# A change to a kernel

A Trainium2 kernel in raw Bass. Each change is traced through the code before it is run; then its result is given, and at the end why.

## The inputs

From the reference program:

~~~python
D_MODEL = 1024
BATCH = 1
SEQ = 512
DEPTH = 1
N_META = 16
HEAD_DIM = 64
SB_HEADS = D_MODEL // (2 * HEAD_DIM)
RW_HEADS = D_MODEL // (2 * HEAD_DIM)
SB_WIDTH = SB_HEADS * HEAD_DIM
RW_WIDTH = RW_HEADS * HEAD_DIM
DECAY_LORA = 64
AAA_LORA = 64
GATE_LORA = 128
RW_SHIFT_WIDTH = 3 * RW_WIDTH + DECAY_LORA + AAA_LORA + GATE_LORA
P_IN = 3 * SB_WIDTH + RW_SHIFT_WIDTH + 2 * D_MODEL
D_FF = -(-8 * D_MODEL // (3 * 256)) * 256
Q_BLOCK = 128
RMS_EPS = 1e-6
GN_EPS = 64e-5
kernel_name = 'hybrid_stickbreak_rwkv7_block'
_drawn_inputs = setup_inputs
def setup_inputs(seed: int = 0) -> dict:
    key = jax.random.key(seed)
    ks = jax.random.split(key, 26)
    nrm = lambda k, shape, s: jax.random.normal(k, shape, jnp.float32) * s
    L = DEPTH
    return {
        'x': nrm(ks[0], (BATCH, SEQ, D_MODEL), 1.0),
        'meta_tokens': nrm(ks[1], (N_META, D_MODEL), 1.0),
        'norm_mix_pre': 1.0 + nrm(ks[2], (L, D_MODEL), 0.05),
        'norm_mix_post': 1.0 + nrm(ks[3], (L, D_MODEL), 0.05),
        'w_in': nrm(ks[4], (L, D_MODEL, P_IN), D_MODEL ** -0.5),
        'rw_shift_mu': jax.random.uniform(ks[5], (L, RW_SHIFT_WIDTH), jnp.float32),
        'rw_decay_up': nrm(ks[6], (L, DECAY_LORA, RW_WIDTH), 0.5 * DECAY_LORA ** -0.5),
        'rw_decay_base': jax.random.uniform(ks[7], (L, RW_WIDTH), jnp.float32, -6.0, -1.0),
        'rw_aaa_up': nrm(ks[8], (L, AAA_LORA, RW_WIDTH), AAA_LORA ** -0.5),
        'rw_aaa_base': nrm(ks[9], (L, RW_WIDTH), 0.1),
        'rw_gate_up': nrm(ks[10], (L, GATE_LORA, RW_WIDTH), GATE_LORA ** -0.5),
        'rw_k_k': 0.85 + nrm(ks[11], (L, RW_WIDTH), 0.1),
        'rw_k_a': 1.0 + nrm(ks[12], (L, RW_WIDTH), 0.1),
        'rw_r_k': nrm(ks[13], (L, RW_HEADS, HEAD_DIM), 0.1),
        'rw_ln_gain': 1.0 + nrm(ks[14], (L, RW_WIDTH), 0.05),
        'rw_ln_bias': nrm(ks[15], (L, RW_WIDTH), 0.02),
        'w_branch_sb': nrm(ks[16], (L, SB_WIDTH, D_MODEL), SB_WIDTH ** -0.5),
        'w_branch_rw': nrm(ks[17], (L, RW_WIDTH, D_MODEL), RW_WIDTH ** -0.5),
        'w_out': nrm(ks[18], (L, D_MODEL, D_MODEL), D_MODEL ** -0.5),
        'norm_ffn_pre': 1.0 + nrm(ks[19], (L, D_MODEL), 0.05),
        'norm_ffn_post': 1.0 + nrm(ks[20], (L, D_MODEL), 0.05),
        'w_ffn_gate': nrm(ks[21], (L, D_MODEL, D_FF), D_MODEL ** -0.5),
        'w_ffn_up': nrm(ks[22], (L, D_MODEL, D_FF), D_MODEL ** -0.5),
        'w_ffn_down': nrm(ks[23], (L, D_FF, D_MODEL), D_FF ** -0.5),
    }
def setup_inputs(seed=0):
    import zlib
    import numpy as np
    out = dict(_drawn_inputs(seed))
    spreads = {}
    factors = {'rw_decay_up': 5.002, 'rw_aaa_base': 2.815, 'rw_ln_bias': 5.548}
    for name, (base, spread) in spreads.items():
        noise = np.random.default_rng([zlib.crc32(name.encode()), seed]).standard_normal(out[name].shape)
        drawn = base * np.exp(spread * noise) if base else spread * noise
        out[name] = __import__('jax').numpy.asarray(drawn.astype(out[name].dtype))
    for name, factor in factors.items():
        out[name] = (out[name] * factor).astype(out[name].dtype)
    return out
~~~

## The kernel

This version passes the check below. Parts that the changes do not touch are left out, as marked.

~~~python
from contextlib import ExitStack
import concourse.bass as bass
from concourse import mybir
F32 = mybir.dt.float32
F32R = mybir.dt.float32r
U8 = mybir.dt.uint8
ALU = mybir.AluOpType
ACT = mybir.ActivationFunctionType
P = 128
D = 1024
SEQ = 512
META = 16
T = META + SEQ
HALF = T // 2
KT = D // P
HD = 64
PAIRS = 4
C = 64
PAD = C - META
NC_ = 1 + SEQ // C
TP = NC_ * C
LEVELS = 6
DFF = 2816
FT = DFF // P
QB = SEQ // P
# ... lines 26 to 34 left out
K_ID, K_TRI, K_CTRI, K_BLK, K_LT, K_LE, K_IST, K_RST = 0, 128, 256, 384, 512, 576, 640, 704
NK = K_RST + T
NB = LEVELS * C
# ... lines 38 to 40 left out
ORDER = [("xwa", XWA, 0), ("xg", XG, 0)]
# ... lines 42 to 44 left out
N_IN = len(ORDER)
AHEAD = 3
MERGE = []
for _j in range(KT + AHEAD):
    if _j >= AHEAD:
        MERGE += [("branch", _j - AHEAD)]
    if _j < KT:
        MERGE += [("gate_sb", _j), ("gate_rw", _j)]
U_MIX = N_IN
U_OUT = U_MIX + 3 * KT
U_FFN = U_OUT + KT
U_DOWN = U_FFN + 2 * FT
N_UNITS = U_DOWN + FT
N_FFN_LOOP = 2 * FT // RAW
assert U_FFN % SPL == 0 and 2 * FT % RAW == 0 and RAW % SPL == 0
PREP_PE = ["decay", "aaa", "norm"]
# ... lines 61 to 76 stand in the diff
             "E1": ([], ["exp1"], [], []), "E0": ([], ["exp0"], [], []),
             "L1": ([], ["ln1"], ["max1"], []), "L0": ([], ["ln0"], ["max0"], []),
             "H1": ([], [], ["hi1", "lo1"], []), "H0": ([], [], ["hi0", "lo0"], []),
             **{f"C{_j}": ([f"C{_j}"], [], [f"s{_j}"], []) for _j in range(5)},
             "V1": ([], ["w1"], [], []), "V0": ([], ["w0", "wm"], [], []),
             "O": (["O"], ["o"], [], [])}
ITEMS = {"inv": INV_ITEMS, "seq": SEQ_ITEMS, "att": ATT_ITEMS}
# ... lines 84 to 92 left out
OUT_ORDER = (3, 0, 1, 2)
DOWN_ORDER = (2, 3, 0, 1)
# ... lines 95 to 103 left out
TAIL_FFN = ["silu", "act", "hi", "lo"]
TAIL_2_ACT = tail_steps([["sq_a", "sq_b", "root"]])
TAIL_2 = tail_steps([["gain_a", "mean_a", "gain_b", "rec", "res_a", "res_b"]])
FFN_AT = len(TAIL_1)
# ... lines 108 to 110 left out
def mixing_order():
    heads = 2 * PAIRS
    att = [("att", 0, f"Q{j}") for j in range(5)]
    for h in range(heads):
        for s in ("M", "E1", "O-", "E0", "L1", "L0", "H1", "Q0", "H0", "C3", "Q1", "C2", "Q2", "C1", "Q3", "V1",
                  "C0", "Q4", "C4", "V0"):
            if s == "O-":
                att += [("att", h - 1, "O")] if h else []
            elif s[0] == "Q":
                att += [("att", h + 1, s)] if h + 1 < heads else []
# ... lines 121 to 148 stand in the diff
def upto(steps, kind, n, step):
    return steps.index((kind, n, step)) + 1
def build(nc, x, meta, w_in, w_sb, w_rw, w_out, w_g, w_u, w_d, decay_up, aaa_up, gate_up,
          vecs, g_mix_pre, g_mix_post, g_ffn_pre, g_ffn_post, kf, kb, out):
    with ExitStack() as ctx:
        def sem(name):
            return ctx.enter_context(nc.semaphore(name))
# ... lines 156 to 158 left out
        def sb(name, shape, dt=F32):
            size = 1
            for n in shape[1:]:
                size *= n
            size *= 1 if dt == U8 else 4
            t = nc.alloc_sbuf_tensor_at(name, shape, dt, offset=cursor[0])
            cursor[0] += (size + 31) // 32 * 32
            assert cursor[0] <= end, (name, cursor[0], end)
            return t
# ... lines 168 to 173 left out
        bytes_ = sb("byte_masks", [P, NB], U8)
# ... lines 175 to 177 left out
        ident = consts[:, K_ID:K_ID + P]
        blk = consts[:, K_BLK:K_BLK + P]
        st_lt = consts[:, K_LT:K_LT + C]
        st_id = consts[:, K_IST:K_IST + C]
        st_le = consts[:, K_LE:K_LE + C]
# ... lines 183 to 191 left out
        qT = sb("qT", [P, PAIRS, SEQ])
        kv_at = cursor[0]
        kT = sb("kT", [P, PAIRS, T])
        vtok = sb("v_tok", [P, QB, 512])
        vmeta = sb("v_meta", [META, 512])
        ar = sb("a_r", [P, 2, PAIRS, TP])
        bk_at = cursor[0]
        bt = sb("b_t", [P, PAIRS, TP])
        kt = sb("k_t", [P, PAIRS, TP])
        vv = sb("v_t", [P, PAIRS, TP])
        sg = sb("sig_xg", [P, T])
        bonus = sb("bonus", [P, PAIRS, SEQ])
        pc = sb("p_chunk", [P, PAIRS, NC_])
# ... lines 205 to 230 left out
        cursor[0] = max(cursor[0], norm_end)
        vrow = sb("vec_rows", [NVEC, P])
        lora = sb("lora", [P, 512])
# ... lines 234 to 246 stand in the diff
        sp_ = sb("softplus", [P, NS])
        cursor[0] = sp_at
        sp_lo = sb("softplus_lo", [P, NS], F32R)
# ... lines 250 to 252 left out
        mg_hi = sb("merged_hi", [P, KT, SEQ], F32R)
        mg_lo = sb("merged_lo", [P, KT, SEQ], F32R)
        sig_t = [sb(f"sig_t{i}", [P, SEQ]) for i in range(2 * AHEAD)]
# ... lines 256 to 267 left out
        def at(offset, name, shape, dt=F32):
# ... lines 269 to 280 left out
        act_lo = sb("act_lo", [P, FT, SEQ], F32R)
        assert cursor[0] <= mix_at + 32768
        ztok2 = [at(act_at + 4096 * b, f"z_out{b}", [P, D]) for b in range(QB)]
        zsq = [sb(f"z_sq{i}", [P, 512]) for i in range(2 * QB)]
        assert cursor[0] <= act_at + (FT - HELD) * SEQ * 4
        psum = ctx.enter_context(nc.psum_tensor("psum", [P, 8, 512], F32))
        def bank(b, n=512):
            return psum[:, b, 0:n]
        def both(b):
# ... lines 290 to 295 stand in the diff
        gain_in = sem("gain_in")
        vec_in = sem("vec_in")
        const_in = sem("const_in")
# ... lines 299 to 315 left out
        in_out = sem("in_out")
# ... lines 317 to 326 left out
        mix_pe, mix_act, mix_dve, mix_pool = (sem(f"mix_{e}") for e in ("pe", "act", "dve", "pool"))
# ... lines 328 to 388 left out
        def products(u, w0, outs, xh, xl, kts, last=False):
# ... lines 390 to 392 left out
            for i, k in enumerate(kts):
                for w, xs in ((hi, xh), (hi, xl), (lo, xh)):
                    for o, (c0, c1) in outs:
                        mm = nc.tensor.matmul(o, w[:, (w0 + i) * P:(w0 + i + 1) * P], xs[:, k, c0:c1],
                                              start=(n == 0), stop=(n == total - 1))
                    n += 1
            return mm
        WIDTH = [SEQ - P * j for j in range(QB)] + [SEQ]
# ... lines 401 to 409 stand in the diff
            return slice(h * C, (h + 1) * C)
        def y_of(p):
            return ar[:, 0, p, C:TP]
        @block.sync
        def _(sp):
            sp.dma_start(xb[4][0:META, :], meta).then_inc(x_in[4], 16)
            sp.dma_start(xb[0][:], x[0:P, :]).then_inc(x_in[0], 16)
            sp.dma_start(g_row[:], g_mix_pre.to_broadcast([P, D])).then_inc(gain_in, 16)
            sp.dma_start(ident, kf[:, K_ID:K_ID + P]).then_inc(ident_in, 16)
# ... lines 419 to 423 left out
            for dst, src in ((masks_f[:], kb), (consts[:, K_TRI:NK], kf[:, K_TRI:NK]), (lora[0:64, :], decay_up),
                             (lora[64:P, :], aaa_up), (gup[:], gate_up)):
# ... lines 426 to 432 stand in the diff
                        sp.dma_start(grows[:, i, :], g.to_broadcast([P, D])).then_inc(rows_in, 16)
                    for b in OUT_ORDER:
                        sp.dma_start(resid[:, b, :], x[b * P:(b + 1) * P, :]).then_inc(resid_in, 16)
            with sp.Fori(0, N_FFN_LOOP) as i:
                for s in range(RAW):
                    sp.wait_ge(w_split, i * RAW + (U_FFN + s - RAW + 1))
# ... lines 439 to 453 left out
        def _(pool):
# ... lines 455 to 487 left out
            for t in zs:
                g.memset(t[:, OFF[4]:NS], 0.0).then_inc(mix_zero, 1)
            pool.wait_ge(mix_zero, N_ZERO)
            steps = 0
            for kind, n, item in MIXING:
                if any((kind, n, s) in MIX_POOL for s in ITEMS[kind][item][3]) and steps:
                    pool.wait_ge(mix_pool, steps)
                steps += sum((kind, n, s) in MIX_POOL for s in ITEMS[kind][item][3])
# ... lines 496 to 511 stand in the diff
                    pool.wait_ge(mix_act, upto(MIX_ACT, "att", h, f"z{j}"))
                    d = zs[h % 2][:, OFF[j]:OFF[j] + P]
                    g.affine_select(out=d, in_=d, compare_op=ALU.is_gt, fill=HIDDEN, base=0,
                                    pattern=[[1, P]], channel_multiplier=-1).then_inc(mix_pool, 1)
            pool.wait_ge(osb_h, 1)
            g.tensor_sub(osb_lo[:], qT[:], osb_hi[:].bitcast(F32)).then_inc(osb_l, 1)
            for item, r in LATE:
# ... lines 519 to 533 left out
        def _(act):
# ... lines 535 to 566 left out
            for u, (kind, f, p) in enumerate(ORDER):
# ... lines 568 to 616 left out
                if 19 <= u < 23:
                    act.wait_ge(v_tp, u - 18)
                    o = u - 19
                    s_.activation(vtok[:, :, P * o:P * o + P], quads(4, P), ACT.Copy).then_inc(v_out, 1)
                    s_.activation(vmeta[:, P * o:P * o + P], psum[0:META, 5, 0:P], ACT.Copy).then_inc(v_out, 1)
            act.wait_ge(mix_zero, N_ZERO)
# ... lines 623 to 644 stand in the diff
                    if s[0] == "Q":
# ... lines 646 to 652 stand in the diff
                        part = sp_[:, PART[int(s[1])]]
                        s_.activation(part, part, ACT.Exp).then_inc(mix_act, 1)
                    if s[0] == "L":
                        act.wait_ge(mix_act, upto(MIX_ACT, "att", h, f"exp{s[1]}"))
                        part = sp_[:, PART[int(s[1])]]
                        s_.activation(part, part, ACT.Ln, bias=1.0).then_inc(mix_act, 1)
                    if s == "V1":
                        act.wait_ge(mix_dve, upto(MIX_DVE, "att", h, "s2"))
                        w = z_h[:, OFF[2]:OFF[4]]
                        s_.activation(w, w, ACT.Exp).then_inc(mix_act, 1)
                    if s == "V0":
                        act.wait_ge(mix_dve, upto(MIX_DVE, "att", h, "s0"))
                        w = z_h[:, 0:OFF[2]]
                        s_.activation(w, w, ACT.Exp).then_inc(mix_act, 1)
                        act.wait_ge(mix_dve, upto(MIX_DVE, "att", h, "s4"))
                        w = z_h[0:META, OFF[4]:NS]
# ... lines 669 to 675 stand in the diff
                    act.wait_ge(mix_act, len(MIX_ACT))
                    act.wait_ge(mix_pool, len(MIX_POOL))
                    act.wait_ge(mix_pe, len(MIX_PE))
                    act.wait_ge(eps_ok, 2)
                    s_.activation(osb_hi[:], qT[:], ACT.Copy).then_inc(osb_h, 1)
# ... lines 681 to 779 left out
        def _(dve):
# ... lines 781 to 818 left out
            for u, (kind, f, p) in enumerate(ORDER):
# ... lines 820 to 851 left out
                if q in range(PAIRS) and step == 2:
# ... lines 853 to 863 left out
                    v_.tensor_scalar(kmod[:], a_gate[:], vcol[:, V_KA + q:V_KA + q + 1],
                                     vcol[:, NVEC + q:NVEC + q + 1], ALU.mult, ALU.add).then_inc(prep_dve, 1)
                    dve.wait_ge(prep_dve, after(PREP_DVE, q, "k_a"))
                    v_.tensor_mul(kmod[:], kmod[:], kp[q % 2][:]).then_inc(prep_dve, 1)
                    dve.wait_ge(prep_dve, after(PREP_DVE, q, "kmod"))
                    v_.scalar_tensor_tensor(rkp[:], rp[q % 2][:], vcol[:, V_RK + q:V_RK + q + 1], kmod[:],
# ... lines 870 to 907 stand in the diff
                    if h:
                        dve.wait_ge(mix_pe, upto(MIX_PE, "att", h - 1, "C4"))
                    for i in (1, 0):
                        v_.tensor_scalar(sp_[:, PART[i]], zs[h % 2][:, PART[i]], BIG_Z, None,
                                         ALU.min).then_inc(mix_dve, 1)
                if kind == "att" and s[0] == "L":
                    dve.wait_ge(mix_act, upto(MIX_ACT, "att", h, f"ln{s[1]}"))
# ... lines 915 to 922 left out
                if kind == "att" and s[0] == "C":
                    j = int(s[1])
                    rows = META if j == 4 else P
# ... lines 926 to 1049 left out
        def _(pe):
# ... lines 1051 to 1068 left out
            for u, (kind, f, p) in enumerate(ORDER):
# ... lines 1070 to 1082 left out
                if q in range(PAIRS) and step == 0:
# ... lines 1084 to 1086 left out
                    for i, (c0, c1) in enumerate(hv):
                        mm = t_.matmul(bank(4 + i, HALF), lora[0:64, q * P:q * P + P], twx[0:64, c0:c1], start=True, stop=True)
                    mm.then_inc(prep_pe, 1)
                if q - 1 in range(PAIRS) and step == 0:
                    pe.wait_ge(prep_dve, after(PREP_DVE, q - 1, "rk"))
                    for i, (c0, c1) in enumerate(hv):
                        mm = t_.matmul(bank(6 + i, HALF), blk, rkp[:, c0:c1], start=True, stop=True)
                    mm.then_inc(bonus_pe, 1)
                if q in range(PAIRS) and step == 1:
# ... lines 1096 to 1098 left out
                    for i, (c0, c1) in enumerate(hv):
                        mm = t_.matmul(bank(6 + i, HALF), lora[64:P, q * P:q * P + P], twx[64:P, c0:c1], start=True, stop=True)
                    mm.then_inc(prep_pe, 1)
                    pe.wait_ge(prep_act, after(PREP_ACT, q, "ksq"))
                    for i, (c0, c1) in enumerate(hv):
                        mm = t_.matmul(bank(4 + i, HALF), blk, ksq[:, c0:c1], start=True, stop=True)
                    mm.then_inc(prep_pe, 1)
                if 19 <= u < 23:
# ... lines 1107 to 1112 left out
                    for b4 in range(QB):
                        t_.transpose(quads(4, P)[:, b4, :], vst[o % 2][:, META + P * b4:META + P * b4 + P], ident)
                    t_.transpose(psum[0:META, 5, 0:P], vst[o % 2][:, 0:META], ident).then_inc(v_tp, 1)
            pe.wait_ge(in_out, N_IN - 1)
            pe.wait_ge(v_out, 2 * PAIRS)
            pe.wait_ge(prep_dve, PAIRS * len(PREP_DVE))
# ... lines 1119 to 1211 stand in the diff
                        if j == 3:
                            pe.wait_ge(mix_dve, upto(MIX_DVE, "att", h, "lo1"))
                        else:
                            i = 0 if j == 4 else j + 1
                            pe.wait_ge(mix_dve, upto(MIX_DVE, "att", h, f"s{i}"))
                            for part in (sp_hi, sp_lo):
                                t_.matmul(psum[:, CBANK, SEQ - WIDTH[i]:SEQ], tri_r[:, P:2 * P],
                                          part[:, OFF[i]:OFF[i] + WIDTH[i]], start=False, stop=False,
                                          skip_group_check=True)
                        for part in (sp_hi, sp_lo):
                            mm = t_.matmul(psum[0:kn, CBANK, SEQ - WIDTH[j]:SEQ], tri_r[0:kn, 0:kn],
                                           part[0:kn, OFF[j]:OFF[j] + WIDTH[j]], start=(j == 3 and part is sp_hi),
# ... lines 1224 to 1231 stand in the diff
                        for j in range(QB):
                            mm = t_.matmul(ps[:, SEQ - WIDTH[j]:SEQ], vtok[:, j, vc], z_h[:, OFF[j]:OFF[j] + WIDTH[j]],
                                           start=False, stop=(j == QB - 1))
                        mm.then_inc(mix_pe, 1)
            for kind, i in LATE:
                if kind == "osb":
                    pe.wait_ge(mix_act, len(MIX_ACT))
                    pe.wait_ge(mix_dve, len(MIX_DVE))
# ... lines 1240 to 1322 left out
            early, late = DOWN_ORDER[:2], DOWN_ORDER[2:]
            turns = [(k, b) for bs in (early, late) for k in range(2) for b in bs] + \
                    [(k, b) for k in range(2, FT - HELD) for b in DOWN_ORDER]
            for k, b in turns:
# ... lines 1327 to 1329 left out
                mm = block_products(U_DOWN + k, k, b, act_hi, act_lo, range(2), FT)
                if b == DOWN_ORDER[-1]:
                    mm.then_inc(w_used, 1)
            for b in DOWN_ORDER:
                for h in range(2):
                    for k in range(FT - HELD, FT):
                        if b == DOWN_ORDER[0] and h == 0:
                            pe.wait_ge(w_split, U_DOWN + k + 1)
                        mm = block_products(U_DOWN + k, k, b, act_hi, act_lo, (h,), FT)
                    mm.then_inc(blocks_done, 1)
def tables():
# ... lines 1341 to 1350 left out
    f[:, K_LE:K_LE + C] = s <= t
    f[:, K_IST:K_IST + C] = s == t
# ... lines 1353 to 1359 stand in the diff
    import concourse.bacc as bacc
    from concourse.bass_utils import run_bass_kernel_spmd
# ... lines 1362 to 1380 left out
~~~

## The check

Each version is built for the chip and then run in the instruction-level simulator with its race detector on. The run must end, and the outputs must be finite and agree with the reference within bounds. A version can fail by a data race, a semaphore race, a deadlock, NaN or inf, wrong values, a read of memory that it has not written, or a refusal by the build. The simulator fills memory that was never written with NaN and refuses most reads of bytes that still belong to an earlier tile. The race detector takes semaphore waits and drains, with what follows from them, as order. Queue order serves between TensorE's matmuls and transposes, except in the row-tile case below; on another engine it does not order a compute instruction's write after an earlier compute instruction's read, whatever the distance. It also counts as data races, when nothing orders them, two engines on one PSUM bank and 32-partition quadrant, reads included; two matmuls from different row tiles of one tiling mode into one bank and quadrant; and two Pool instructions in which different Q7 cores both read or both write the same 16 partitions, the cores being counted from each operand's start partition. A wait on an engine's compute instruction covers its earlier compute instructions. Most reads of SBUF or PSUM bytes last written under another tensor's name are refused, padding included.

## Change 1, to the kernel above

~~~diff
--- before.py
+++ after.py
@@ -61,16 +61,17 @@
 PREP_ACT = ["sig", "ksq", "aaa", "inc", "inv", "exc", "rnorm"]
 PREP_DVE = ["csum", "max", "recip", "kkn", "a", "bneg", "b", "k_a", "kmod", "rk"]
 PREP_POOL = ["csum_x", "kk", "chunk", "r", "k"]
-INV_ITEMS = {"A": (["A"], [], ["aab", "xt0", "arb"], ["ixt"]),
-             **{f"W{_j}": ([f"W{_j}"], [f"w{_j}"], [], []) for _j in range(1, LEVELS)},
-             **{f"Y{_j}": ([f"Y{_j}"], [], [f"xt{_j}"], []) for _j in range(1, LEVELS)},
-             **{f"R{_j}": ([f"R{_j}"], [f"x{_j}"], [], []) for _j in range(LEVELS - 1)}}
-SEQ_ITEMS = {"B": ([], [], [], ["bh"]),
-             "F": (["F", "T0"], ["bh"], ["aak", "ark"], []),
-             "K": ([], [], [], ["kh"]),
-             "T": (["T1", "T2"], ["kh"], ["v"], []),
+BATCHES = [tuple(range(c, min(c + 2, NC_))) for c in range(0, NC_, 2)]
+INV_ITEMS = {"A": (["A", "L"], [], ["x0", "aab"], ["ident"]),
+             **{f"W{_j}": ([f"W{_j}", f"R{_j - 1}"], [f"w{_j}", f"xt{_j - 1}"], [], []) for _j in range(1, LEVELS)},
+             **{f"Y{_j}": ([f"Y{_j}"], [], [f"x{_j}"], []) for _j in range(1, LEVELS)}}
+SEQ_ITEMS = {"F": (["F", "RB"], [], ["aak", "ark", "arb"], []),
+             "B": ([], [], [], ["bh", "kh"]),
+             "T": (["T0", "T1", "T2"], ["bh", "kh"], ["v"], []),
+             "Z1": (["Z1"], [], [], []),
              "Z": (["Z"], ["z"], [], []),
              "SA": (["SA"], ["sa"], ["decay"], []),
+             "S1": (["OUT1"], [], [], []),
              "S": (["OUT", "S"], ["out"], ["s"], [])}
 ATT_ITEMS = {**{f"Q{_j}": ([f"Q{_j}"], [f"z{_j}"], [], [f"m{_j}"] if _j < 4 else []) for _j in range(5)},
              "M": ([], [], ["min1", "min0"], []),
@@ -121,28 +122,32 @@
             else:
                 att += [("att", h, s)]
     att += [("att", heads - 1, "O")]
-    inverse = ["A", "R0"] + [f"{s}{j}" for j in range(1, LEVELS) for s in ("W", "Y", "R")][:-1]
-    half = len(inverse) // 2
-    rounds = half * (NC_ - 1) + len(inverse) + 2
+    inverse = ["A"] + [f"{s}{j}" for j in range(1, LEVELS) for s in ("W", "Y")]
+    n = len(inverse)
+    lines = {}
+    for b, chunks in enumerate(BATCHES):
+        for k, item in enumerate(inverse):
+            lines.setdefault(n * b + k, []).append(("inv", b, item))
+        for e, c in enumerate(chunks):
+            for at, item in ((-3, "F"), (-3, "B"), (-2, "T"), (-1, "Z1"), (-1, "Z"), (0, "SA"), (1, "S1"), (1, "S")):
+                lot = lines.setdefault(n * (b + 1) + 5 * e + at, [])
+                lot.insert(0 if item in ("Z1", "S1") else len(lot), ("seq", c, item))
+    rounds = max(lines) + 1
     order = []
     taken = 0
     for r in range(rounds):
-        seq = []
-        for c in range(NC_):
-            for at, item in ((-7, "B"), (-6, "F"), (-6, "K"), (-4, "T"), (-3, "Z"), (0, "SA"), (1, "S")):
-                if r == half * c + len(inverse) + at:
-                    seq.append(("seq", c, item))
-        lots = [[("inv", c, inverse[r - half * c]) for c in range(e, NC_, 2) if 0 <= r - half * c < len(inverse)]
-                for e in range(2)] + [seq]
+        lots = lines[r] + [None]
         for i, lot in enumerate(lots):
-            order += lot
-            upto = (3 * r + i + 1) * len(att) // (3 * rounds)
-            order += att[taken:upto]
-            taken = upto
+            order += [lot] if lot else []
+            upto = (len(lots) * r + i + 1) * len(att) // (len(lots) * rounds)
+            order += att[taken:max(taken, upto)]
+            taken = max(taken, upto)
     return order
 MIXING = mixing_order()
 LAST_C = NC_ - 1
 LEFT_OUT = [("seq", LAST_C, s) for s in ("T0", "T1", "S", "bh", "kh", "decay", "s")]
+LEFT_OUT += [("seq", 0, s) for s in ("Z1", "OUT1")]
+LEFT_OUT += [("inv", b, s) for b in range(len(BATCHES)) for s in (f"R{LEVELS - 1}",)]
 MIX_PE, MIX_ACT, MIX_DVE, MIX_POOL = (
     [(kind, n, step) for kind, n, item in MIXING for step in ITEMS[kind][item][e] if (kind, n, step) not in LEFT_OUT]
     for e in range(4))
@@ -234,13 +239,12 @@
         cursor[0] = mix_at
         def st(name):
             return sb(name, [P, PAIRS, C])
-        xt = [st(f"xt{i}") for i in range(3)]
-        arb = [st(f"arb{i}") for i in range(3)]
-        xx = [st(f"x{i}") for i in range(2)]
-        ww = [st(f"w{i}") for i in range(2)]
-        aab = [st(f"aab{i}") for i in range(2)]
-        aak, ark, bh, kh, v_tm, z_st, sa_st, s_st = (
-            st(n) for n in ("aak", "ark", "bh", "kh", "v_tm", "z_st", "sa_st", "s_st"))
+        def batch(name):
+            return sb(name, [P, 2, 4, C])
+        xt = [batch(f"xt{i}") for i in range(2)]
+        aab, xx, ww = (batch(n) for n in ("aab", "x_inv", "w_inv"))
+        arb, aak, ark, bh, kh, v_tm, z_st, sa_st, s_st = (
+            st(n) for n in ("arb", "aak", "ark", "bh", "kh", "v_tm", "z_st", "sa_st", "s_st"))
         NS = 1280 + SEQ
         zs = [sb(f"scores{i}", [P, NS]) for i in range(2)]
         sp_at = cursor[0]
@@ -290,6 +294,10 @@
             return psum[:, b:b + 2, 0:HALF]
         def halves(ap):
             return ap.rearrange("p (a b) -> p a b", a=2)
+        def sides(b, c0, m, n=C, n0=0, n1=C):
+            return psum[:, b:b + 2, c0:c0 + m * n].rearrange("p b (m n) -> p b m n", n=n)[:, :, :, n0:n1]
+        def by_side(ap):
+            return ap.rearrange("p (b q) n -> p b q n", b=2)
         def quads(b, n):
             return psum[:, b, 0:PAIRS * n].rearrange("p (q n) -> p q n", q=PAIRS)
         ident_in = sem("ident_in")
@@ -401,9 +409,8 @@
         OFF = [sum(WIDTH[:j]) for j in range(QB + 1)]
         KEYS = [(META + P * j, P) for j in range(QB)] + [(0, META)]
         PART = (slice(0, NS // 2), slice(NS // 2, NS))
-        I0, I1 = (0, 2), (1, 3)
-        S0, S1 = 4, 5
-        CBANK, QBANK = 6, 7
+        IB, SB_ = 0, 2
+        CBANK, QBANKS = 4, (5, 6)
         def cols(c):
             return slice(c * C, (c + 1) * C)
         def head(h):
@@ -426,7 +433,7 @@
                 sp.dma_start(dst, src).then_inc(const_in, 16)
             for u in range(2, U_FFN):
                 load_unit(sp, u)
-                if u == U_FFN - 3:
+                if u == U_FFN - 1:
                     sp.wait_ge(w_used, U_OUT)
                     sp.wait_ge(mrg_dve, 4 * KT)
                     for i, g in enumerate((g_mix_post, g_ffn_pre, g_ffn_post)):
@@ -496,16 +503,14 @@
                 c = h = n
                 e = c % 2
                 if (kind, item) == ("inv", "A"):
-                    if c >= 3:
-                        pool.wait_ge(mix_pe, upto(MIX_PE, "seq", c - 3, "SA"))
-                    g.tensor_copy(xt[c % 3][:], st_id.unsqueeze(1).to_broadcast([P, PAIRS, C])).then_inc(mix_pool, 1)
+                    if n:
+                        pool.wait_ge(mix_pe, upto(MIX_PE, "inv", n - 1, f"R{LEVELS - 2}"))
+                    g.tensor_copy(xx[:].rearrange("p b m n -> p (b m) n"),
+                                  st_id.unsqueeze(1).to_broadcast([P, 8, C])).then_inc(mix_pool, 1)
                 if (kind, item) == ("seq", "B") and c != LAST_C:
-                    pool.wait_ge(mix_pe, upto(MIX_PE, "inv", c, "A"))
+                    pool.wait_ge(mix_pe, upto(MIX_PE, "seq", c, "RB"))
                     pcb = pc[:, :, c:c + 1].to_broadcast([P, PAIRS, C])
                     g.tensor_tensor(bt[:, :, cols(c)], bt[:, :, cols(c)], pcb, ALU.mult).then_inc(mix_pool, 1)
-                if (kind, item) == ("seq", "K") and c != LAST_C:
-                    pool.wait_ge(mix_pe, upto(MIX_PE, "seq", c, "F"))
-                    pcb = pc[:, :, c:c + 1].to_broadcast([P, PAIRS, C])
                     g.tensor_tensor(kt[:, :, cols(c)], kt[:, :, cols(c)], pcb, ALU.mult).then_inc(mix_pool, 1)
                 if kind == "att" and item[0] == "Q" and item != "Q4":
                     j = int(item[1])
@@ -623,22 +628,25 @@
             for kind, n, s in MIXING:
                 c = h = n
                 e = c % 2
-                if kind == "inv" and s[0] in "RW":
-                    act.wait_ge(mix_pe, upto(MIX_PE, "inv", c, s))
-                    dst, bnk = (xx[e], I1[e]) if s[0] == "R" else (ww[e], I0[e])
-                    s_.activation(dst[:], quads(bnk, C), ACT.Copy).then_inc(mix_act, 1)
-                if kind == "seq":
-                    for name, it, bnk, dst in (("T0", "F", S1, bh), ("T1", "T", S0, kh)):
-                        if s == it and c != LAST_C:
-                            act.wait_ge(mix_pe, upto(MIX_PE, "seq", c, name))
-                            s_.activation(dst[:], quads(bnk, C), ACT.Copy).then_inc(mix_act, 1)
-                    for name, bnk, dst in (("Z", S0, z_st), ("SA", S1, sa_st)):
-                        if s == name:
-                            act.wait_ge(mix_pe, upto(MIX_PE, "seq", c, name))
-                            s_.activation(dst[:], quads(bnk, C), ACT.Copy).then_inc(mix_act, 1)
-                    if s == "S":
-                        act.wait_ge(mix_pe, upto(MIX_PE, "seq", c, "OUT"))
-                        s_.activation(ar[:, 0, :, cols(c)], quads(S0, C), ACT.Copy).then_inc(mix_act, 1)
+                if kind == "inv" and s[0] == "W":
+                    j = int(s[1])
+                    m = 2 * len(BATCHES[n])
+                    act.wait_ge(mix_pe, upto(MIX_PE, "inv", n, f"R{j - 1}"))
+                    s_.activation(ww[:, :, 0:m, :], sides(IB, 0, m), ACT.Copy).then_inc(mix_act, 1)
+                    s_.activation(xt[n % 2][:, :, 0:m, :], sides(IB, 256, m), ACT.Copy).then_inc(mix_act, 1)
+                if kind == "seq" and s == "T" and c != LAST_C:
+                    act.wait_ge(mix_pe, upto(MIX_PE, "seq", c, "T2"))
+                    s_.activation(by_side(bh[:]), sides(SB_, 0, 2), ACT.Copy).then_inc(mix_act, 1)
+                    s_.activation(by_side(kh[:]), sides(SB_, 128, 2), ACT.Copy).then_inc(mix_act, 1)
+                if kind == "seq" and s == "Z":
+                    act.wait_ge(mix_pe, upto(MIX_PE, "seq", c, "Z"))
+                    s_.activation(by_side(z_st[:]), sides(SB_, 0, 2), ACT.Copy).then_inc(mix_act, 1)
+                if kind == "seq" and s == "SA":
+                    act.wait_ge(mix_pe, upto(MIX_PE, "seq", c, "SA"))
+                    s_.activation(by_side(sa_st[:]), sides(SB_, 0, 2), ACT.Copy).then_inc(mix_act, 1)
+                if kind == "seq" and s == "S":
+                    act.wait_ge(mix_pe, upto(MIX_PE, "seq", c, "OUT" if c == LAST_C else "S"))
+                    s_.activation(by_side(ar[:, 0, :, cols(c)]), sides(SB_, 0, 2), ACT.Copy).then_inc(mix_act, 1)
                 if kind == "att":
                     hp, hr = h // 2, h % 2
                     z_h = zs[h % 2]
@@ -646,7 +654,7 @@
                         j = int(s[1])
                         rows = META if j == 4 else P
                         act.wait_ge(mix_pe, upto(MIX_PE, "att", h, s))
-                        s_.activation(z_h[0:rows, OFF[j]:OFF[j] + WIDTH[j]], psum[0:rows, QBANK, 0:WIDTH[j]],
+                        s_.activation(z_h[0:rows, OFF[j]:OFF[j] + WIDTH[j]], psum[0:rows, QBANKS[j % 2], 0:WIDTH[j]],
                                       ACT.Copy).then_inc(mix_act, 1)
                     if s[0] == "E":
                         act.wait_ge(mix_dve, upto(MIX_DVE, "att", h, f"min{s[1]}"))
@@ -669,7 +677,7 @@
                         s_.activation(w, w, ACT.Exp).then_inc(mix_act, 1)
                     if s == "O":
                         act.wait_ge(mix_pe, upto(MIX_PE, "att", h, "O"))
-                        s_.activation(qT[hr * HD:(hr + 1) * HD, hp, :], psum[hr * HD:(hr + 1) * HD, QBANK, :],
+                        s_.activation(qT[hr * HD:(hr + 1) * HD, hp, :], psum[hr * HD:(hr + 1) * HD, QBANKS[1], :],
                                       ACT.Copy).then_inc(mix_act, 1)
             for kind, i in LATE:
                 if kind == "osb":
@@ -870,38 +878,42 @@
                                             ALU.mult, ALU.mult).then_inc(prep_dve, 1)
             dve.wait_ge(mix_zero, N_ZERO)
             v_.tensor_copy(tri_r[:], consts[:, K_TRI:K_TRI + 2 * P]).then_inc(tri_ok, 1)
-            def pairs_of(ap):
-                return ap.unsqueeze(1).to_broadcast([P, PAIRS, ap.shape[1]])
+            def sides_of(ap, m):
+                return ap.unsqueeze(1).unsqueeze(1).to_broadcast([P, 2, m, ap.shape[1]])
             for kind, n, s in MIXING:
                 c = h = n
                 e = c % 2
                 if kind == "inv" and s == "A":
-                    dve.wait_ge(mix_pe, upto(MIX_PE, "inv", c, "A"))
-                    ab, rb = quads(I0[e], P)[:, :, 0:C], quads(I0[e], P)[:, :, C:P]
-                    v_.tensor_tensor(aab[e][:], ab, pairs_of(st_lt), ALU.mult).then_inc(mix_dve, 1)
-                    dve.wait_ge(mix_pool, upto(MIX_POOL, "inv", c, "ixt"))
-                    v_.copy_predicated(xt[c % 3][:], pairs_of(bytes_[:, 0:C]), ab).then_inc(mix_dve, 1)
-                    v_.tensor_tensor(arb[c % 3][:], rb, pairs_of(st_le), ALU.mult).then_inc(mix_dve, 1)
+                    m = 2 * len(BATCHES[n])
+                    dve.wait_ge(mix_pe, upto(MIX_PE, "inv", n, "L"))
+                    dve.wait_ge(mix_pool, upto(MIX_POOL, "inv", n, "ident"))
+                    v_.copy_predicated(xx[:, :, 0:m, :], sides_of(bytes_[:, 0:C], m), sides(IB, 256, m)).then_inc(mix_dve, 1)
+                    v_.tensor_tensor(aab[:, :, 0:m, :], sides(IB, 0, m), sides_of(st_lt, m), ALU.mult).then_inc(mix_dve, 1)
                 if kind == "inv" and s[0] == "Y":
-                    dve.wait_ge(mix_pe, upto(MIX_PE, "inv", c, s))
-                    m = int(s[1]) * C
-                    v_.copy_predicated(xt[c % 3][:], pairs_of(bytes_[:, m:m + C]), quads(I1[e], C)).then_inc(mix_dve, 1)
+                    m = 2 * len(BATCHES[n])
+                    dve.wait_ge(mix_pe, upto(MIX_PE, "inv", n, s))
+                    c0 = int(s[1]) * C
+                    dst = xt[n % 2] if s == f"Y{LEVELS - 1}" else xx
+                    v_.copy_predicated(dst[:, :, 0:m, :], sides_of(bytes_[:, c0:c0 + C], m), sides(IB, 0, m)).then_inc(mix_dve, 1)
                 if kind == "seq" and s == "F":
-                    dve.wait_ge(mix_pe, upto(MIX_PE, "seq", c, "F"))
-                    ak, rk = quads(S0, P)[:, :, 0:C], quads(S0, P)[:, :, C:P]
-                    v_.tensor_tensor(aak[:], ak, pairs_of(st_lt), ALU.mult).then_inc(mix_dve, 1)
-                    v_.tensor_tensor(ark[:], rk, pairs_of(st_le), ALU.mult).then_inc(mix_dve, 1)
+                    dve.wait_ge(mix_pe, upto(MIX_PE, "seq", c, "RB"))
+                    ak, rk = sides(SB_, 0, 2, P), sides(SB_, 0, 2, P, C, P)
+                    v_.tensor_tensor(by_side(aak[:]), ak, sides_of(st_lt, 2), ALU.mult).then_inc(mix_dve, 1)
+                    v_.tensor_tensor(by_side(ark[:]), rk, sides_of(st_le, 2), ALU.mult).then_inc(mix_dve, 1)
+                    v_.tensor_tensor(by_side(arb[:]), sides(SB_, 256, 2), sides_of(st_le, 2), ALU.mult).then_inc(mix_dve, 1)
                 if kind == "seq" and s == "T":
                     dve.wait_ge(mix_pe, upto(MIX_PE, "seq", c, "T2"))
-                    v_.tensor_copy(v_tm[:], quads(S1, C)).then_inc(mix_dve, 1)
+                    if c != LAST_C:
+                        dve.wait_ge(mix_act, upto(MIX_ACT, "seq", c, "kh"))
+                    v_.tensor_copy(by_side(v_tm[:]), sides(SB_, 256, 2)).then_inc(mix_dve, 1)
                 if kind == "seq" and s == "SA" and c != LAST_C:
                     dve.wait_ge(mix_pe, upto(MIX_PE, "seq", c, "SA"))
                     pcb = pc[:, :, c:c + 1].to_broadcast([P, PAIRS, C])
                     v_.tensor_tensor(z_st[:], s_st[:], pcb, ALU.mult).then_inc(mix_dve, 1)
                 if kind == "seq" and s == "S" and c != LAST_C:
-                    dve.wait_ge(mix_pe, upto(MIX_PE, "seq", c, "S"))
+                    dve.wait_ge(mix_act, upto(MIX_ACT, "seq", c, "out"))
                     dve.wait_ge(mix_dve, upto(MIX_DVE, "seq", c, "decay"))
-                    v_.tensor_tensor(s_st[:], quads(S1, C), z_st[:], ALU.add).then_inc(mix_dve, 1)
+                    v_.tensor_tensor(by_side(s_st[:]), sides(SB_, 128, 2), by_side(z_st[:]), ALU.add).then_inc(mix_dve, 1)
                 if kind == "att" and s == "M":
                     dve.wait_ge(mix_act, upto(MIX_ACT, "att", h, "z4"))
                     dve.wait_ge(mix_pool, upto(MIX_POOL, "att", h, "m3"))
@@ -1119,93 +1131,133 @@
             pe.wait_ge(bonus_dve, PAIRS)
             pe.wait_ge(mix_zero, N_ZERO)
             pe.wait_ge(w_split, U_MIX + 1)
-            def heads(outs, terms):
-                for p in range(PAIRS):
-                    for i, (w, m) in enumerate(terms):
-                        for hd in (head(0), head(1)):
-                            mm = t_.matmul(outs[hd, p, :], w(hd, p), m(hd, p), start=(i == 0), stop=(i == len(terms) - 1))
+            def rows(p, hd, moved):
+                return head(hd ^ (p // 2 & moved))
+            def one(bnk, c0, n, moved, p, term, first, last):
+                at, w, m = term
+                o0 = c0 + p % 2 * n
+                for hd in range(2):
+                    k = rows(p, hd, at)
+                    mm = t_.matmul(psum[rows(p, hd, moved), bnk + p // 2, o0:o0 + n], w(k, p), m(k, p),
+                                   start=first, stop=last, skip_group_check=True)
+                return mm
+            def heads(bnk, c0, n, moved, terms, opened=0):
+                rest = terms[opened:]
+                for q in range(2):
+                    for i in range(len(terms)):
+                        mm = one(bnk, c0, n, moved, q, terms[i], q == 0 and i == 0, i == len(terms) - 1)
+                        if i < len(rest):
+                            mm = one(bnk, c0, n, moved, 2 + q, rest[i], not opened and q == 0 and i == 0, i == len(rest) - 1)
+                return mm
+            def opening(bnk, c0, n, moved, term):
+                for p in (2, 3):
+                    mm = one(bnk, c0, n, moved, p, term, p == 2, False)
                 return mm
             def whole(t):
-                return lambda hd, p: t[hd, p, :]
-            def identity(hd, p):
-                return st_id[hd, :]
+                return lambda k, p: t[k, p, :]
+            def identity(k, p):
+                return st_id[k, :]
+            def of_batch(t, e):
+                return lambda k, p: t[k, p // 2, 2 * e + p % 2, :]
             LAST = LEVELS - 1
             pe.wait_ge(tri_ok, 1)
             for kind, n, s in MIXING:
                 c = h = n
-                e = c % 2
-                at_c = lambda t: lambda hd, p: t[hd, p, cols(c)]
-                a_and_r = lambda hd, p: ar[hd, :, p, cols(c)]
+                if kind == "inv":
+                    chunks = BATCHES[n]
+                    x_t = xt[n % 2]
                 if kind == "inv" and s == "A":
-                    if c == 1:
-                        pe.wait_ge(in_out, N_IN)
-                    if c >= 2:
-                        pe.wait_ge(mix_act, upto(MIX_ACT, "inv", c - 2, f"w{LAST}"))
-                    heads(quads(I0[e], P), [(at_c(bt), a_and_r)]).then_inc(mix_pe, 1)
-                if kind == "inv" and s[0] == "R":
-                    pe.wait_ge(mix_dve, upto(MIX_DVE, "inv", c, f"xt{s[1]}"))
-                    heads(quads(I1[e], C), [(whole(xt[c % 3]), identity)]).then_inc(mix_pe, 1)
+                    if n:
+                        pe.wait_ge(mix_dve, upto(MIX_DVE, "inv", n - 1, f"x{LAST}"))
+                    for e, c in enumerate(chunks):
+                        mm = heads(IB, 2 * C * e, C, 1, [(0, lambda k, p: bt[k, p, cols(c)], lambda k, p: ar[k, 0, p, cols(c)])])
+                    mm.then_inc(mix_pe, 1)
+                    for e, c in enumerate(chunks):
+                        mm = heads(IB, 256 + 2 * C * e, C, 1, [(0, lambda k, p: ar[k, 0, p, cols(c)], lambda k, p: bt[k, p, cols(c)])])
+                    mm.then_inc(mix_pe, 1)
                 if kind == "inv" and s[0] == "W":
                     j = int(s[1])
-                    pe.wait_ge(mix_act, upto(MIX_ACT, "inv", c, f"x{j - 1}"))
-                    if j == 1:
-                        pe.wait_ge(mix_dve, upto(MIX_DVE, "inv", c, "arb"))
-                    heads(quads(I0[e], C), [(whole(aab[e]), whole(xx[e]))]).then_inc(mix_pe, 1)
+                    pe.wait_ge(mix_dve, upto(MIX_DVE, "inv", n, "aab" if j == 1 else f"x{j - 1}"))
+                    for e in range(len(chunks)):
+                        mm = heads(IB, 2 * C * e, C, 0, [(1, of_batch(aab, e), of_batch(xx, e))])
+                    mm.then_inc(mix_pe, 1)
+                    for e in range(len(chunks)):
+                        mm = heads(IB, 256 + 2 * C * e, C, 0, [(1, of_batch(xx, e), identity)])
+                    mm.then_inc(mix_pe, 1)
                 if kind == "inv" and s[0] == "Y":
-                    pe.wait_ge(mix_act, upto(MIX_ACT, "inv", c, f"w{s[1]}"))
-                    heads(quads(I1[e], C), [(whole(ww[e]), whole(xt[c % 3]))]).then_inc(mix_pe, 1)
+                    pe.wait_ge(mix_act, upto(MIX_ACT, "inv", n, f"xt{int(s[1]) - 1}"))
+                    for e in range(len(chunks)):
+                        if s == f"Y{LAST}":
+                            mm = heads(IB, 2 * C * e, C, 0, [(0, of_batch(ww, e), of_batch(x_t, e))])
+                        else:
+                            mm = heads(IB, 2 * C * e, C, 1, [(0, of_batch(x_t, e), of_batch(ww, e))])
+                    mm.then_inc(mix_pe, 1)
                 if kind == "seq" and s == "F":
-                    if c:
+                    if c == 0:
+                        pe.wait_ge(in_out, N_IN)
+                    else:
                         pe.wait_ge(mix_act, upto(MIX_ACT, "seq", c - 1, "out"))
-                    heads(quads(S0, P), [(at_c(kt), a_and_r)]).then_inc(mix_pe, 1)
-                    if c != LAST_C:
-                        pe.wait_ge(mix_pool, upto(MIX_POOL, "seq", c, "bh"))
-                        if c:
-                            pe.wait_ge(mix_dve, upto(MIX_DVE, "seq", c - 1, "s"))
-                        heads(quads(S1, C), [(at_c(bt), identity)]).then_inc(mix_pe, 1)
+                        pe.wait_ge(mix_dve, upto(MIX_DVE, "seq", c - 1, "s"))
+                    heads(SB_, 0, P, 1, [(0, lambda k, p: kt[k, p, cols(c)], lambda k, p: ar[k, :, p, cols(c)])]).then_inc(mix_pe, 1)
+                    heads(SB_, 256, C, 1, [(0, lambda k, p: bt[k, p, cols(c)], lambda k, p: ar[k, 1, p, cols(c)])]).then_inc(mix_pe, 1)
                 if kind == "seq" and s == "T":
-                    pe.wait_ge(mix_dve, upto(MIX_DVE, "seq", c, "ark"))
+                    pe.wait_ge(mix_dve, upto(MIX_DVE, "seq", c, "arb"))
                     if c != LAST_C:
                         pe.wait_ge(mix_pool, upto(MIX_POOL, "seq", c, "kh"))
-                        heads(quads(S0, C), [(at_c(kt), identity)]).then_inc(mix_pe, 1)
-                        pe.wait_ge(mix_act, upto(MIX_ACT, "seq", c, "bh"))
-                    elif c:
-                        pe.wait_ge(mix_dve, upto(MIX_DVE, "seq", c - 1, "s"))
-                    heads(quads(S1, C), [(at_c(vv), identity)]).then_inc(mix_pe, 1)
+                        heads(SB_, 0, C, 1, [(0, lambda k, p: bt[k, p, cols(c)], identity)]).then_inc(mix_pe, 1)
+                        heads(SB_, 128, C, 1, [(0, lambda k, p: kt[k, p, cols(c)], identity)]).then_inc(mix_pe, 1)
+                    heads(SB_, 256, C, 1, [(0, lambda k, p: vv[k, p, cols(c)], identity)]).then_inc(mix_pe, 1)
+                a_c = lambda k, p: ar[k, 0, p, cols(c)]
+                r_c = lambda k, p: ar[k, 1, p, cols(c)]
+                if kind == "seq" and s == "Z1" and c:
+                    pe.wait_ge(mix_dve, upto(MIX_DVE, "seq", c, "v"))
+                    opening(SB_, 0, C, 0, (0, a_c, whole(s_st))).then_inc(mix_pe, 1)
                 if kind == "seq" and s == "Z":
-                    if c != LAST_C:
-                        pe.wait_ge(mix_act, upto(MIX_ACT, "seq", c, "kh"))
-                    pe.wait_ge(mix_dve, upto(MIX_DVE, "seq", c, "v"))
-                    a_c = lambda hd, p: ar[hd, 0, p, cols(c)]
-                    heads(quads(S0, C), [(a_c, whole(s_st)), (whole(aak), whole(v_tm))][0 if c else 1:]).then_inc(mix_pe, 1)
+                    if c:
+                        pe.wait_ge(mix_pe, upto(MIX_PE, "seq", c, "Z1"))
+                        heads(SB_, 0, C, 0, [(0, a_c, whole(s_st)), (1, whole(aak), whole(v_tm))], opened=1).then_inc(mix_pe, 1)
+                    else:
+                        pe.wait_ge(mix_dve, upto(MIX_DVE, "seq", c, "v"))
+                        heads(SB_, 0, C, 0, [(1, whole(aak), whole(v_tm))]).then_inc(mix_pe, 1)
                 if kind == "seq" and s == "SA":
+                    b, e = divmod(c, 2)
                     pe.wait_ge(mix_act, upto(MIX_ACT, "seq", c, "z"))
-                    pe.wait_ge(mix_dve, upto(MIX_DVE, "inv", c, f"xt{LAST}"))
-                    heads(quads(S1, C), [(whole(xt[c % 3]), whole(z_st))]).then_inc(mix_pe, 1)
+                    pe.wait_ge(mix_dve, upto(MIX_DVE, "inv", b, f"x{LAST}"))
+                    heads(SB_, 0, C, 1, [(0, of_batch(xt[b % 2], e), whole(z_st))]).then_inc(mix_pe, 1)
                     if c == LAST_C:
                         products(U_MIX, 0, [(bank(0), (META, T))], h_hi, h_lo, range(KT)).then_inc(w_used, 1)
+                if kind == "seq" and s == "S1" and c:
+                    pe.wait_ge(mix_act, upto(MIX_ACT, "seq", c, "sa"))
+                    opening(SB_, 0, C, 0, (0, whole(s_st), r_c)).then_inc(mix_pe, 1)
                 if kind == "seq" and s == "S":
-                    pe.wait_ge(mix_act, upto(MIX_ACT, "seq", c, "sa"))
-                    r_c = lambda hd, p: ar[hd, 1, p, cols(c)]
-                    heads(quads(S0, C), [(whole(s_st), r_c), (whole(v_tm), whole(ark)),
-                                         (whole(sa_st), whole(arb[c % 3]))][0 if c else 1:]).then_inc(mix_pe, 1)
+                    late = [(1, whole(v_tm), whole(ark)), (1, whole(sa_st), whole(arb))]
+                    if c:
+                        pe.wait_ge(mix_pe, upto(MIX_PE, "seq", c, "OUT1"))
+                        heads(SB_, 0, C, 0, [(0, whole(s_st), r_c)] + late, opened=1).then_inc(mix_pe, 1)
+                    else:
+                        pe.wait_ge(mix_act, upto(MIX_ACT, "seq", c, "sa"))
+                        heads(SB_, 0, C, 0, late).then_inc(mix_pe, 1)
                     if c == LAST_C:
                         continue
-                    heads(quads(S1, C), [(whole(bh), whole(sa_st)), (whole(kh), whole(v_tm))]).then_inc(mix_pe, 1)
+                    heads(SB_, 128, C, 0, [(1, whole(bh), whole(sa_st)), (1, whole(kh), whole(v_tm))]).then_inc(mix_pe, 1)
                 if kind == "att":
                     hp, hr = h // 2, h % 2
-                    rows = slice(hr * HD, (hr + 1) * HD)
+                    lanes = slice(hr * HD, (hr + 1) * HD)
                     if s[0] == "Q":
                         j = int(s[1])
                         k0, kn = KEYS[j]
-                        if j:
-                            pe.wait_ge(mix_act, upto(MIX_ACT, "att", h, f"z{j - 1}"))
-                        elif h >= 2:
-                            pe.wait_ge(mix_act, upto(MIX_ACT, "att", h - 2, "o"))
-                        elif h:
-                            pe.wait_ge(mix_act, upto(MIX_ACT, "att", 0, "z4"))
-                        t_.matmul(psum[0:kn, QBANK, 0:WIDTH[j]], kT[rows, hp, k0:k0 + kn],
-                                  qT[rows, hp, SEQ - WIDTH[j]:SEQ], start=True, stop=True).then_inc(mix_pe, 1)
+                        if j >= 2:
+                            pe.wait_ge(mix_act, upto(MIX_ACT, "att", h, f"z{j - 2}"))
+                        elif h and j == 0:
+                            pe.wait_ge(mix_act, upto(MIX_ACT, "att", h - 1, "z4"))
+                        elif h and j == 1:
+                            pe.wait_ge(mix_act, upto(MIX_ACT, "att", h - 1, "z3"))
+                            if h >= 2:
+                                pe.wait_ge(mix_act, upto(MIX_ACT, "att", h - 2, "o"))
+                        if h == 2 * PAIRS - 2 and j == 0:
+                            pe.wait_ge(in_out, N_IN)
+                        t_.matmul(psum[0:kn, QBANKS[j % 2], 0:WIDTH[j]], kT[lanes, hp, k0:k0 + kn],
+                                  qT[lanes, hp, SEQ - WIDTH[j]:SEQ], start=True, stop=True).then_inc(mix_pe, 1)
                     if s[0] == "C":
                         j = int(s[1])
                         kn = KEYS[j][1]
@@ -1224,8 +1276,9 @@
                                            stop=(j == 4 and part is sp_lo), skip_group_check=True)
                         mm.then_inc(mix_pe, 1)
                     if s == "O":
-                        ps = psum[rows, QBANK, :]
+                        ps = psum[lanes, QBANKS[1], :]
                         z_h = zs[h % 2]
+                        pe.wait_ge(mix_act, upto(MIX_ACT, "att", min(h + 1, 2 * PAIRS - 1), "z3"))
                         pe.wait_ge(mix_act, upto(MIX_ACT, "att", h, "wm"))
                         vc = slice(h * HD, (h + 1) * HD)
                         t_.matmul(ps, vmeta[:, vc], z_h[0:META, OFF[4]:NS], start=True, stop=False)
@@ -1353,7 +1406,8 @@
     f[:, K_RST:K_RST + T] = (np.arange(T)[None, :] + PAD) % C != 0
     b = np.zeros((P, NB), np.float32)
     for j in range(LEVELS):
-        b[:, j * C:(j + 1) * C] = (t >> (j + 1) == s >> (j + 1)) & (t >> j & 1 == 1) & (s >> j & 1 == 0)
+        late, early = (t, s) if j == LEVELS - 1 else (s, t)
+        b[:, j * C:(j + 1) * C] = (late >> (j + 1) == early >> (j + 1)) & (late >> j & 1 == 1) & (early >> j & 1 == 0)
     return f, b
 def kernel(**inputs):
     import numpy as np
~~~

### Trace

1. Hunks in order.
 - Item tables: `BATCHES` pairs chunks (five batches, the last holding only chunk 8). `INV_ITEMS`/`SEQ_ITEMS` get new step names.
 - `mixing_order`: schedule by `lines`. `LEFT_OUT` gains Z1/OUT1 of chunk 0.
 - SBUF: `batch` tensors `xt`, `aab`, `x_inv`, `w_inv` as [P,2,4,64], nine `st` tensors.
 - Views `sides`, `by_side`. Banks: inverse 0–1, sequence 2–3, `CBANK` 4, `QBANKS` 5 and 6.
 - Sync: row loads after unit U_FFN-1 instead of U_FFN-3.
 - Pool: identity into `xx`; both B products in one item.
 - ScalarE, VectorE, TensorE: evacuations and matmuls for the new layout. Masks: levels 0–4 transposed.

2. Schedule. `inverse` has 11 items, so inverse lines run 0–54. Sequence lines are `n*(b+1)+5*e+at`, and the last is 55+1 = 56, so `rounds` = 57 and every `lines[r]` exists.
 - Batch 0: F,B for chunk 0 on line 8, T on 9, Z1,Y5,Z on 10, SA on 11, S1,S on 12. Chunk 1: 13 to 17. Chunk 2's F is on 19.
 - Chunk 8: 52 to 56.
 The last slice of `att` reaches 57·len/57, so none is lost.

3. Do increments match the tables? PE A gives A, L; W gives W, R; F gives F, RB; T gives three, or T2 alone for chunk 8; S gives OUT, S, with S left out for 8. ScalarE W gives w, xt; T gives bh, kh. VectorE A gives x0, aab; F gives three. Pool A gives one, B two. All agree in order. The `R5` entry names nothing and is harmless.

4. Space: five batch tensors at 2048 B plus nine at 1024 B is 19456 B, against twenty at 1024 B = 20480 B before. It shrinks, and `zs` slides down 1 KiB. `s_st` keeps its name, and chunk 0's `decay` reads it, so its zeroing must lie in the unprinted `mix_zero` memsets.

5. Algebra. L has rows t, columns s; masks of levels 0–4 use (late, early) = (s, t), hence row late. `xx` is X, R gives `xx.T` = xt, W gives A·X, and Y1–Y4 give `xt.T @ ww` = XAX into `xx`. Y5 gives `ww.T @ xt` into xt with the untransposed mask. SA uses xt as before. Consistent.

6. Half placement for pairs 2, 3. A/L outputs are moved, so `aab` and `xx` are moved, and W/R read with `at`=1. `ww` and xt come back natural; Y1–Y4 read natural and write moved, Y5 writes natural. F, RB, T and SA write moved; Z and S read those with `at`=1 and `s_st`, `a_c`, `r_c` with 0. All agree.

7. Do different row tiles meet in one bank and quadrant? In the side-1 bank, output half H comes from row half H^at^moved. A, L, W, R, Y1–Y4, F, RB, T, SA and the `at`=1 terms all use H^1. Only Y5, Z1 and S1 use H.
 - Y5 follows R4, but waits `xt4`, which ScalarE raises after R4. The next A waits `x5`.
 - Z1 waits `v`, after T2; Z then does `pe.wait_ge(mix_pe, upto(MIX_PE, "seq", c, "Z1"))`. S1 waits `sa`; S waits OUT1.
 - In `heads` with `opened=1`, pairs 2, 3 run only `rest`, all H^1. Side 0 always uses H. Ordered.

8. Accumulation bits. `start` is set on the first matmul of q=0 per bank and half; q=1 finds its columns' bits clear and overwrites, as the Trainium skill's PSUM page states for disjoint columns. In Z, pair 2's opening cleared bank 3, pair 3 overwrote, and the rest add with `start=False`. The S group at column 128 clears bits only after OUT's group is complete; data remains. L and the e=1 starts likewise follow single-matmul groups.

9. Inverse waits, batch n. Pool overwrites `xx` after R4 of n-1, its last reader. VectorE waits L and `ident`; W1 waits `aab`, after x0. ScalarE waits R; Y waits the second copy; VectorE waits Y; the next W waits `x_j`. Thus banks 0–1 have one engine at a time. `xt[n%2]` is rewritten at line 11n+1, after SA of the odd chunk of n-2 at line 11(n-1)+5; the R wait covers it. A's VectorE write of `aab` follows W5 of n-1 by the L wait.

10. Sequence waits. RB read before Pool scales bt: Pool waits RB, which covers A, L and F. T waits `kh`. Would ScalarE and VectorE read banks 2–3 together after T2? VectorE waits `kh` of ScalarE except for chunk 8, where ScalarE has no T copy. After S, ScalarE waits S and VectorE waits `out`. The next F waits `out` and `s`. `z_st`: `decay` waits PE SA, `s` waits decay, and the next z copy follows F's wait on `s`. Closed.

11. Attention banks. Bank 5: Q0, Q2, Q4; Q0 of h+1 waits z4 of h, Q2 waits z0, Q4 waits z2. Bank 6: Q1, Q3, O. Q1 of h waits z3 of h-1 and `o` of h-2, the last O issued before it. O of h waits z3 of h+1, already issued in the previous head's round. O of 7 follows O of 6, whose copy precedes `wm` of 7 on ScalarE; a wait covers earlier ones. C3 waits `lo1`, after s4 of h-1. No wait points forward, so no cycle appears.

12. Input tail. Before, A of chunk 0 and R0 used banks 0–1 with only N_IN-1 known, and chunk 1 on bank 2 waited N_IN. Now bank 2 first appears at F of chunk 0, which waits N_IN. Banks 4–6 are used earlier than that; preparation there is closed by `v_out`, `prep_dve` and `bonus_dve`. Head 6's Q0 also waits N_IN.

13. Operands. Views have partition plus three free dims; VectorE multiplies take one PSUM input. `tensor_copy` on Pool is SBUF to SBUF. Pool's two B instructions start at partition 0, with the same cores. Legal on what is printed.

14. Sync: waits `w_used` U_OUT and `mrg_dve` are unchanged; two more unit loads precede them. Those need earlier splits and uses of mixing and output units, which the printed lines do not tie to `rows_in`. No cycle is seen.

15. Open points. Pool now writes `xx` at mix_at+6144 with only the `mix_zero` wait printed before it; the earlier tenants there are left out. LATE's bank use after mixing is left out too; the first product goes to bank 0 after `x5`, and the `osb` entry waits all of `mix_act` and `mix_dve`. Whether any LATE product touches banks 2–3 before that is not printed.

16. Weighing: no printed line yields a fault. The riskiest new access is the mixed-row-tile accumulation in bank 3, closed by the `mix_pe` waits on Z1 and OUT1. A pass is expected; the remaining doubt is a race in the unprinted bank and buffer reuse.

Verdict before the run: it passes the check (chance of passing: 77 in 100).

### Result

The version passed the check. It also gave the right result on a Trainium2 chip.

## Why change 1 passed

A near version failed with a data race:

~~~text
PsumBankConflict: PSUM bank conflict (core 0): Activation READ(psum) and the earlier PE WRITE(psum) both use PSUM bank 0, partitions 0-31, and nothing orders them: the earlier instruction is PE instruction #1308 and engine Activation is only synchronized with PE instructions through #1295.
Prior Instruction I-4244 :  PE Matmult out=[dt.float32@psum_set+448:[[4096, 64], [1, 64]]] in=[dt.float32@consts_57_set+640:[[1232, 64], [1, 64]], dt.float32@x_inv_124_set+192:[[512, 64], [1, 64]]] start_tensor_calc=False stop_tensor_calc=True tile_size=(64, 64) tile_position=(0, 0) 
[cut]
~~~

From that version to this one (the hunks that bear on the fault; 6 others are left out):

~~~diff
--- before.py
+++ after.py
@@ -628,7 +632,6 @@
                     j = int(s[1])
                     m = 2 * len(BATCHES[n])
-                    act.wait_ge(mix_pe, upto(MIX_PE, "inv", n, s))
+                    act.wait_ge(mix_pe, upto(MIX_PE, "inv", n, f"R{j - 1}"))
                     s_.activation(ww[:, :, 0:m, :], sides(IB, 0, m), ACT.Copy).then_inc(mix_act, 1)
-                    act.wait_ge(mix_pe, upto(MIX_PE, "inv", n, f"R{j - 1}"))
                     s_.activation(xt[n % 2][:, :, 0:m, :], sides(IB, 256, m), ACT.Copy).then_inc(mix_act, 1)
                 if kind == "seq" and s == "T" and c != LAST_C:
~~~

The easiest place to break is the W/R pair in banks 0 and 1. The W products fill columns from 0 and the R transposes fill columns from 256, so two engines can meet in one bank at disjoint columns. The case is decided by the checker's bank-and-quadrant rule. The PSUM skill page gives the chip's form: a different address in the same bank and quadrant still collides.

The guard is `act.wait_ge(mix_pe, upto(MIX_PE, "inv", n, f"R{j - 1}"))`, placed before the `ww` copy. R is issued after W, so this one wait covers both.

The near version waited only on W (`"inv", n, s`) before that copy and on R after it. Its message matches. The PE write goes to `psum_set+448`, which is 256 + 128 + 64 (e=1, p=1), from `x_inv_124_set+192` and a `consts` operand: an R matmul. Instruction #1308 is the 13th after #1295, and p=1, e=1, first half is the 13th of the 16 R matmuls of a two-chunk batch. #1295 is therefore the last W. The Activation read is likely the `ww` copy, since the message does not print it.

After both copies, Y waits for `xt{j-1}` before PE writes these banks again.

The trace in hindsight. Step 9 decided it: "ScalarE waits R", ahead of the first copy too, is the order whose absence raised the near version's message. Step 16 ranked the bank 3 accumulation as riskiest; the near run stopped at the bank 0 read instead, so it says nothing about bank 3. Steps 4, 12, 14 and 15 rested on left-out lines: the zeroing of `s_st`, earlier bank use, load order, earlier tenants of the `xx` bytes, and LATE bank use. The pass settles these for the checker. The right result on the chip is separate evidence for values and completion there.

To carry over. When two matmul groups are packed into different columns of one PSUM bank and quadrant, and TensorE does not wait for the read of the first group before it issues the second, check that the engine reading the first group waits for the second, because disjoint columns give no protection.
